# A change to a kernel

A Trainium2 kernel in Tile. Each change is traced through the code before it is run; then its result is given, and at the end why.

## The inputs

From the reference program:

~~~python
D_MODEL = 4096
BATCH = 1
SEQ = 256
DEPTH = 1
MIX_WIDTH = D_MODEL
W_A = MIX_WIDTH // 2
W_B = MIX_WIDTH - W_A
CHUNK = 128
A_HEADS = 16
A_HEAD_DIM = W_A // A_HEADS
HEAD_DIM = 128
B_HEADS = W_B // HEAD_DIM
B_KV_HEADS = 4
B_GROUP = B_HEADS // B_KV_HEADS
IDX_HEADS = 32
IDX_DIM = 128
TOPK_MAX = 256
Q_BLOCK = 128
NUM_BUCKETS = 32
MAX_DISTANCE = 128
EPS = 1e-6
NEG = -1e30
IN_SPLITS = (W_A, W_A, W_A,
             W_B, B_KV_HEADS * HEAD_DIM, B_KV_HEADS * HEAD_DIM, W_B,
             IDX_HEADS * IDX_DIM, IDX_DIM, IDX_HEADS)
N_IN = sum(IN_SPLITS)
kernel_name = "hybrid_gmlp_dsa_adaln_layer"
_first_inputs = setup_inputs
_narrow_inputs = setup_inputs
_drawn_inputs = setup_inputs
def setup_inputs(seed: int = 0) -> dict:
    key = jax.random.key(seed)
    ks = jax.random.split(key, 16)
    f = jnp.float32
    nrm = lambda k, shape: jax.random.normal(k, shape, f)
    return {
        "x": nrm(ks[0], (BATCH, SEQ, D_MODEL)),
        "c": nrm(ks[1], (BATCH, D_MODEL)),
        "w_ada": nrm(ks[2], (DEPTH, D_MODEL, 3 * D_MODEL)) * (0.5 * D_MODEL ** -0.5),
        "b_ada": nrm(ks[3], (DEPTH, 3 * D_MODEL)) * 0.01,
        "norm_g": 1.0 + 0.02 * nrm(ks[4], (DEPTH, D_MODEL)),
        "w_in": nrm(ks[5], (DEPTH, D_MODEL, N_IN)) * D_MODEL ** -0.5,
        "ln_v_g": 1.0 + 0.02 * nrm(ks[6], (DEPTH, W_A)),
        "ln_v_b": 0.02 * nrm(ks[7], (DEPTH, W_A)),
        "w_s": nrm(ks[8], (DEPTH, A_HEADS, CHUNK, CHUNK)) * (0.5 * CHUNK ** -0.5),
        "b_s": 1.0 + 0.1 * nrm(ks[9], (DEPTH, A_HEADS, CHUNK)),
        "q_norm_g": 1.0 + 0.02 * nrm(ks[10], (DEPTH, HEAD_DIM)),
        "k_norm_g": 1.0 + 0.02 * nrm(ks[11], (DEPTH, HEAD_DIM)),
        "rel_bias": 0.5 * nrm(ks[12], (NUM_BUCKETS, B_HEADS)),
        "out_norm_a_g": 1.0 + 0.02 * nrm(ks[13], (DEPTH, W_A)),
        "out_norm_b_g": 1.0 + 0.02 * nrm(ks[14], (DEPTH, W_B)),
        "w_out": nrm(ks[15], (DEPTH, MIX_WIDTH, D_MODEL)) * MIX_WIDTH ** -0.5,
    }
def setup_inputs(seed=0):
    import zlib
    import numpy as np
    out = dict(_first_inputs(seed))
    spreads = {}
    factors = {'b_ada': 4.719,
     'norm_g': 4.726,
     'ln_v_g': 8.0,
     'ln_v_b': 8.0,
     'b_s': 4.18,
     'q_norm_g': 8.0,
     'k_norm_g': 8.0,
     'out_norm_a_g': 8.0,
     'out_norm_b_g': 8.0}
    for name, (base, spread) in spreads.items():
        noise = np.random.default_rng([zlib.crc32(name.encode()), seed]).standard_normal(out[name].shape)
        drawn = base * np.exp(spread * noise) if base else spread * noise
        out[name] = __import__('jax').numpy.asarray(drawn.astype(out[name].dtype))
    for name, factor in factors.items():
        out[name] = (out[name] * factor).astype(out[name].dtype)
    return out
def setup_inputs(seed=0):
    out = dict(_narrow_inputs(seed))
    wider = {'ln_v_g': 8.08, 'ln_v_b': 8.59, 'out_norm_a_g': 4.43, 'out_norm_b_g': 4.47}
    for name, times in wider.items():
        mean = out[name].mean()
        out[name] = (mean + times * (out[name] - mean)).astype(out[name].dtype)
    return out
def setup_inputs(seed=0):
    import zlib
    import numpy as np
    out = dict(_drawn_inputs(seed))
    spreads = {}
    factors = {}
    for name, (base, spread) in spreads.items():
        noise = np.random.default_rng([zlib.crc32(name.encode()), seed]).standard_normal(out[name].shape)
        drawn = base * np.exp(spread * noise) if base else spread * noise
        out[name] = __import__('jax').numpy.asarray(drawn.astype(out[name].dtype))
    for name, factor in factors.items():
        out[name] = (out[name] * factor).astype(out[name].dtype)
    return out
~~~

## The kernel

This version passes the check below.

~~~python
import math
from contextlib import ExitStack
import concourse.bass as bass
import concourse.tile as tile
from concourse import mybir
from concourse._compat import with_exitstack
from concourse.masks import make_identity
F32 = mybir.dt.float32
F32R = mybir.dt.float32r
AF = mybir.ActivationFunctionType
OP = mybir.AluOpType
AX = mybir.AxisListType
P = 128
NT = 2
D = 4096
KC = D // P
WA = 2048
WB = 2048
O_UA, O_VA, O_GA = 0, 2048, 4096
O_QB, O_KB, O_VB, O_GB = 6144, 8192, 8704, 9216
O_QI, O_KW = 11264, 15360
HEADS, KV, GROUP = 16, 4, 4
IDX_HEADS = 32
TOPK = 64
BUCKETS = 32
MAX_DIST = 128
NB = 384
EPS = 1e-6
FILL = -(2.0 ** 127)
MARK = -1.5 * (2.0 ** 127)
NEG = -1e30
BLOCKS = [4] * 8
WBUFS = 4
LEAD = 9
AHEAD = 3
POOL_EARLY, POOL_REST = 352, 288
@with_exitstack
def layer(ctx, tc, x, c, w_ada, b_ada, norm_g, w_in, ln_v_g, ln_v_b, w_s, b_s, q_norm_g,
          k_norm_g, rel_bias, out_norm_a_g, out_norm_b_g, w_out, onehot, out):
    nc = tc.nc
    PS = bass.MemoryType.PSUM
    cp = ctx.enter_context(tc.tile_pool(name="consts", bufs=1))
    zp = ctx.enter_context(tc.tile_pool(name="z", bufs=1))
    hp = ctx.enter_context(tc.tile_pool(name="h", bufs=1))
    wp = ctx.enter_context(tc.tile_pool(name="w", bufs=WBUFS))
    sp = ctx.enter_context(tc.tile_pool(name="split", bufs=4))
    t4 = ctx.enter_context(tc.tile_pool(name="t4", bufs=5))
    s2 = ctx.enter_context(tc.tile_pool(name="s2", bufs=3))
    tiny = ctx.enter_context(tc.tile_pool(name="tiny", bufs=1))
    mm = ctx.enter_context(tc.tile_pool(name="mm", bufs=2, space=PS))
    ap = ctx.enter_context(tc.tile_pool(name="acc", bufs=1, space=PS))
    ms = ctx.enter_context(tc.tile_pool(name="ms", bufs=2, space=PS))
    dp = ctx.enter_context(tc.tile_pool(name="scratch", bufs=1, space=bass.MemoryType.DRAM))
    pending = []
    small_ones = [0]
    def after(read):
        pending.append(read)
    def flush():
        while pending:
            pending.pop(0)()
    def misc():
        while len(pending) > 1:
            pending.pop(0)()
        small_ones[0] += 1
        return ms.tile([P, 512], F32, name="ms_ps", tag="ms")
    def small(shape, name):
        return tiny.tile(shape, F32, name=name)
    x_t = x[0].rearrange("(n p) d -> p n d", p=P)
    out_t = out[0].rearrange("(n p) d -> p n d", p=P)
    w_in_t = w_in[0].rearrange("(k p) n -> p k n", p=P)
    w_out_t = w_out[0].rearrange("(k p) n -> p k n", p=P)
    w_ada_t = w_ada[0].rearrange("(k p) (s n) -> p k s n", p=P, s=3)
    ssx = small([P, NT, 4], "ssx")
    xs, xT = [], {}
    starts = [sum(BLOCKS[:b]) for b in range(len(BLOCKS))]
    def load_x(i):
        q, n = divmod(i, NT)
        xt = zp.tile([P, 1024], F32, name="xs", tag=("q0", "q1", "v3", "v2", "q3", "q2", "vb", "k")[i])
        nc.sync.dma_start(xt, x_t[:, n, q * 1024:(q + 1) * 1024])
        xs.append(xt)
        junk = t4.tile([P, 1024], F32, name="xjunk", tag="t4")
        nc.scalar.activation(junk, xt, AF.Square, accum_out=ssx[:, n, q:q + 1])
    v1 = s2.tile([P, 512], F32, name="v1", tag="s2")
    v2 = s2.tile([P, 512], F32, name="v2", tag="s2")
    columns = [(v1[0:32, :P], c[0].rearrange("(r k) -> r k", k=P)),
               (v1[32:96, :P], b_ada[0, 0:2 * D].rearrange("(r k) -> r k", k=P)),
               (v1[96:128, :P], norm_g[0].rearrange("(r k) -> r k", k=P)),
               (v2[0:16, :P], out_norm_a_g[0].rearrange("(r k) -> r k", k=P)),
               (v2[16:32, :P], out_norm_b_g[0].rearrange("(r k) -> r k", k=P)),
               (v2[32:48, :P], b_s[0]), (v2[48:49, :P], q_norm_g), (v2[49:50, :P], k_norm_g)]
    for i, (dst, src) in enumerate(columns):
        load_x(i)
        nc.sync.dma_start(dst, src)
    ident = cp.tile([P, P], F32, name="ident")
    make_identity(nc, ident)
    one = cp.tile([P, 1], F32, name="one")
    nc.vector.memset(one, 1.0)
    keep = cp.tile([P, P], F32, name="keep")
    nc.vector.memset(keep, 1.0)
    ones = cp.tile([P, P], F32R, name="ones")
    nc.scalar.activation(ones, keep, AF.Copy)
    nc.gpsimd.affine_select(keep, keep, pattern=[[1, P]], compare_op=OP.is_ge, fill=0.0,
                            base=0, channel_multiplier=-1)
    flip = cp.tile([P, P], F32, name="flip")
    nc.vector.memset(flip, 0.0)
    nc.gpsimd.affine_select(flip, flip, pattern=[[1, P]], compare_op=OP.not_equal, fill=1.0,
                            base=1 - P, channel_multiplier=1)
    mhalf = cp.tile([P, 1], F32, name="mhalf")
    nc.vector.memset(mhalf, -0.5)
    cols1 = cp.tile([P, P], F32, name="cols1")
    tp = misc()
    nc.tensor.transpose(tp[:, :P], v1[:, :P], ident)
    nc.vector.tensor_copy(cols1, tp[:, :P])
    cols2 = cp.tile([P, 50], F32, name="cols2")
    tp = misc()
    nc.tensor.transpose(tp[:, :50], v2[:50, :P], ident[:50, :50])
    nc.vector.tensor_copy(cols2, tp[:, :50])
    csil = cp.tile([P, KC], F32, name="csil")
    nc.scalar.activation(csil, cols1[:, 0:32], AF.Silu)
    b1 = cp.tile([P, KC], F32, name="b1")
    nc.vector.tensor_scalar(b1, cols1[:, 64:96], 1.0, None, op0=OP.add)
    gqk = cp.tile([P, 1], F32, name="gqk")
    nc.vector.tensor_mul(gqk, cols2[:, 48:49], cols2[:, 49:50])
    def rsqrt_mean(dst, ss, n, width, post=None):
        nc.vector.tensor_scalar(dst, ss, 1.0 / width, EPS, op0=OP.mult, op1=OP.add)
        nc.gpsimd.tensor_tensor(dst, dst, mhalf.to_broadcast([P, n]), op=OP.pow)
        if post is not None:
            nc.vector.tensor_scalar(dst, dst, post, None, op0=OP.mult)
    ada_loads = []
    for b_, nk_ in enumerate(BLOCKS):
        if b_:
            per = 4 // nk_
            ada_loads += [(k0, per, 0, 2, starts[b_] * P, nk_ * P) for k0 in range(0, KC, per)]
    ada_loads += [("norm", 1, 0, 1, 512 * g_, 1024) for g_ in range(4)]
    for i_ in range(4):
        ada_loads += [(k0, 1, 2, 1, 1024 * i_, 1024) for k0 in list(range(KC)) + [None]]
    ada_tiles = []
    def load_ada(room=None):
        if ada_loads:
            k0, per, s0, ns, d0, width = ada_loads.pop(0)
            if room:
                wt = zp.tile([P, per, ns, width], F32, name="wa", tag=room)
            else:
                wt = wp.tile([P, per, ns, width], F32, name="wa", tag="wa", bufs=2)
            if k0 == "norm":
                for a, src in enumerate((ln_v_g, ln_v_b)):
                    r = src[0:1, d0:d0 + 512]
                    nc.sync.dma_start(wt[:, 0, 0, a * 512:(a + 1) * 512],
                                      bass.AP(tensor=r.tensor, offset=r.offset, ap=[[0, P], [1, 512]]))
            elif k0 is None:
                nc.sync.dma_start(wt[0:1, 0, 0], b_ada[0:1, 2 * D + d0:2 * D + d0 + width])
            else:
                for kk in range(per):
                    nc.sync.dma_start(wt[:, kk], w_ada_t[:, k0 + kk, s0:s0 + ns, d0:d0 + width])
            ada_tiles.append((wt, room))
    def ada_gemv(ns, width):
        acc = ap.tile([P, 2, 512], F32, name="acc")
        flat = acc.rearrange("p a b -> p (a b)")
        per = 1024 // (ns * width)
        two = per == 2
        for k0 in range(0, KC, per):
            wt, room = ada_tiles.pop(0)
            for kk in range(per):
                k = k0 + kk
                src = wt[:, kk].rearrange("p s w -> p (s w)")
                dst = acc[:, k % 2] if two else flat
                if k < per:
                    nc.vector.tensor_scalar(dst, src, csil[:, k:k + 1], None, op0=OP.mult)
                else:
                    nc.vector.scalar_tensor_tensor(dst, src, csil[:, k:k + 1], dst,
                                                   op0=OP.mult, op1=OP.add)
            if not room:
                load_ada()
            yield
        return acc
    def first_ada():
        w = BLOCKS[0] * P
        acc = ap.tile([P, 2, 512], F32, name="acc")
        nc.vector.memset(acc, 0.0)
        accs = t4.tile([P, 2, 512], F32, name="accs", tag="t4")
        for k in range(KC):
            spare = k % 6 > 1
            wt = wp.tile([P, 2, w], F32, name="wa", tag="raw" if spare else "wa", bufs=WBUFS if spare else 2)
            nc.sync.dma_start(wt, w_ada_t[:, k, 0:2, 0:w])
            i = k // 2
            if k + 1 == KC:
                return accs, acc, wt
            if k % 2 == 0:
                g = 32 * (i % 4)
                for s in range(2):
                    nc.tensor.matmul(acc[g:g + 1, s, :w], csil[:, k:k + 1], wt[:, s], start=i < 4,
                                     stop=i >= KC // 2 - 4)
            elif i == 0:
                nc.vector.tensor_scalar(accs, wt, csil[:, k:k + 1], None, op0=OP.mult)
            else:
                nc.vector.scalar_tensor_tensor(accs, wt, csil[:, k:k + 1], accs, op0=OP.mult, op1=OP.add)
    def end_first_ada(accs, acc, wt):
        half = BLOCKS[0] * P // 2
        for a in (0, half):
            z = accs[:, :, a:a + half]
            nc.vector.scalar_tensor_tensor(z, wt[:, :, a:a + half], csil[:, KC - 1:KC], z, op0=OP.mult, op1=OP.add)
            nc.vector.tensor_add(z, z, acc[:, :, a:a + half])
    def turn_x(b):
        nk = BLOCKS[b]
        if b:
            xT[b] = hp.tile([P, nk, 256], F32, name=f"xT{starts[b]}", tag=f"hl{starts[b]}")
        else:
            xT[b] = zp.tile([P, nk, 256], F32, name="xT0", tag="qi5")
        tp = mm.tile([P, 2, 512], F32, name="x_ps", tag="mm").rearrange("p a b -> p (a b)")
        for j in range(nk):
            q, k = divmod(starts[b] + j, 8)
            for n in range(NT):
                nc.tensor.transpose(tp[:, j * 256 + n * P:j * 256 + (n + 1) * P],
                                    xs[2 * q + n][:, k * P:(k + 1) * P], ident)
        dst = xT[b].rearrange("p a b -> p (a b)")
        if b % 2:
            nc.vector.tensor_copy(dst, tp[:, :nk * 256])
        else:
            nc.scalar.activation(dst, tp[:, :nk * 256], AF.Copy)
    def finish_x():
        rx = small([P, NT], "rx")
        nc.vector.tensor_reduce(rx, ssx, AX.X, OP.add)
        rsqrt_mean(rx, rx, NT, float(D))
        for i in range(8):
            r = rx[:, i % NT:i % NT + 1]
            if i % 2 == 0:
                nc.vector.tensor_scalar(xs[i], xs[i], r, None, op0=OP.mult)
            else:
                nc.scalar.mul(xs[i], xs[i], r)
        turn_x(0)
    h_hi, h_lo, h_both = {}, {}, {}
    def sum_mods(b, accs):
        nk = BLOCKS[b]
        mp = misc()
        for s in range(2):
            for j in range(nk):
                nc.tensor.matmul(mp[:, s * nk + j:s * nk + j + 1], accs[:, s, j * P:(j + 1) * P],
                                 one, start=True, stop=True)
        return mp
    def mods(b, mp):
        k0, nk = starts[b], BLOCKS[b]
        md = tiny.tile([P, 2, 4], F32, name="md", tag="md", bufs=2)
        nc.vector.tensor_add(md[:, 0, :nk], mp[:, 0:nk], cols1[:, 32 + k0:32 + k0 + nk])
        nc.vector.tensor_add(md[:, 1, :nk], mp[:, nk:2 * nk], b1[:, k0:k0 + nk])
        nc.vector.tensor_mul(md[:, 1, :nk], md[:, 1, :nk], cols1[:, 96 + k0:96 + k0 + nk])
        return md
    def modulate(b, md, j, dst):
        for i in (j, j + 1):
            nc.scalar.activation(dst[:, i - j], xT[b][:, i], AF.Identity, scale=md[:, 1, i:i + 1],
                                 bias=md[:, 0, i:i + 1])
    def side_by_side(b, hts):
        both = s2.tile([P, BLOCKS[b], 2, 64], F32R, name="both", tag="s2")
        for i, ht in enumerate(hts):
            j = slice(2 * i, 2 * i + 2)
            nc.scalar.activation(both[:, j, 0], ht[:, :, 64:P], AF.Copy)
            nc.vector.tensor_sub(both[:, j, 1], ht[:, :, 64:P], both[:, j, 0].bitcast(F32))
        for j in range(BLOCKS[b]):
            h_both[starts[b] + j] = both[:, j].rearrange("p a b -> p (a b)")
    def keep_h(b, hh, hl):
        for j in range(BLOCKS[b]):
            h_hi[starts[b] + j] = hh[:, j]
            h_lo[starts[b] + j] = hl[:, j]
    def first_h(sums):
        end_first_ada(*sums)
        accs, nk = sums[0], BLOCKS[0]
        mps = []
        for j in range(0, nk, 2):
            mp = misc()
            for s in range(2):
                for i in range(2):
                    nc.tensor.matmul(mp[:, 2 * s + i:2 * s + i + 1], accs[:, s, (j + i) * P:(j + i + 1) * P],
                                     one, start=True, stop=True)
            mps.append(mp)
        pool_cols[0] = 512
        split(0)
        split(1)
        pool_cols[0] = POOL_EARLY
        hh = hp.tile([P, nk, 256], F32R, name="hh0")
        hts = []
        md = tiny.tile([P, 2, 4], F32, name="md", tag="md", bufs=2)
        hl = hp.tile([P, nk, 256], F32R, name="hl0", tag="hl0")
        for j, mp in zip(range(0, nk, 2), mps):
            c = slice(j, j + 2)
            nc.vector.tensor_add(md[:, 1, c], mp[:, 2:4], b1[:, c])
            nc.vector.tensor_mul(md[:, 1, c], md[:, 1, c], cols1[:, 96 + j:98 + j])
            nc.vector.tensor_add(md[:, 0, c], mp[:, 0:2], cols1[:, 32 + j:34 + j])
            modulate(0, md, j, hh[:, c])
            hts.append(s2.tile([P, 2, 256], F32, name="ht", tag="s2"))
            for i in (j, j + 1):
                nc.vector.tensor_scalar(hts[-1][:, i - j], xT[0][:, i], md[:, 1, i:i + 1], md[:, 0, i:i + 1],
                                        op0=OP.mult, op1=OP.add)
            nc.vector.tensor_sub(hl[:, c], hts[-1], hh[:, c].bitcast(F32))
        keep_h(0, hh, hl)
        return hts
    def all_h():
        for b in range(1, len(BLOCKS)):
            acc = yield from ada_gemv(2, BLOCKS[b] * P)
            accs = t4.tile([P, 2, 512], F32, name="accs", tag="t4")
            nc.scalar.activation(accs, acc, AF.Copy)
            later(7, make_h(b, accs), 7)
            yield
    def make_h(b, accs):
        k0, nk = starts[b], BLOCKS[b]
        mp = sum_mods(b, accs)
        box = []
        after(lambda: box.append(mods(b, mp)))
        yield
        if not box:
            flush()
        md = box[0]
        hh = hp.tile([P, nk, 256], F32R, name=f"hh{k0}")
        hts, hl = [], None
        for j in range(0, nk, 2):
            modulate(b, md, j, hh[:, j:j + 2])
            yield
            hts.append(s2.tile([P, 2, 256], F32, name="ht", tag="s2"))
            modulate(b, md, j, hts[-1])
            yield
        hl = hp.tile([P, nk, 256], F32R, name=f"hl{k0}", tag=f"hl{k0}")
        for j in range(0, nk, 2):
            nc.gpsimd.tensor_sub(hl[:, j], hts[j // 2][:, 0], hh[:, j].bitcast(F32))
            nc.vector.tensor_sub(hl[:, j + 1], hts[j // 2][:, 1], hh[:, j + 1].bitcast(F32))
            if j + 2 == nk:
                h_both.clear()
                side_by_side(b, hts)
                keep_h(b, hh, hl)
            yield
    beside = []
    pool_cols = [POOL_EARLY]
    def later(steps, gen, tiles, after=0, first=False):
        b = [gen, steps / tiles, -after * steps / tiles]
        beside.insert(0, b) if first else beside.append(b)
        return b
    def tick():
        small_ones[0] = 0
        for b in list(beside):
            b[2] += b[1]
        for b in list(beside):
            if small_ones[0] > 1:
                break
            again = False
            while b[2] >= 1.0:
                b[2] -= 1.0
                if again:
                    flush()
                again = True
                if next(b[0], "end") == "end":
                    beside.remove(b)
                    break
    def finish(*which):
        for b in which or list(beside):
            flush()
            for _ in b[0]:
                flush()
            if b in beside:
                beside.remove(b)
    visits = []
    stream = []
    def visit(src, parts, ks, c0, w, read, packed=False, before=None):
        v = dict(src=src, parts=parts, ks=ks, c0=c0, w=w, read=read, packed=packed, before=before)
        visits.append(v)
        for i in range(0, len(ks), 2):
            stream.append((v, i))
    raws = {}
    def load_w(t):
        if t >= len(stream) or t in raws:
            return
        v, i = stream[t]
        nk, w, c0 = min(2, len(v["ks"]) - i), v["w"], v["c0"]
        raw = wp.tile([P, 2, 512], F32, name="raw")
        raw = raw[:, :nk]
        nc.sync.dma_start(raw[:, :, :w], v["src"][:, v["ks"][i]:v["ks"][i] + nk, c0:c0 + w])
        raws[t] = raw
    halves = {}
    def split(t):
        raw, w = raws.pop(t), stream[t][0]["w"]
        nk = raw.shape[1]
        hi = [sp.tile([P, 512], F32R, name="whi") for _ in range(nk)]
        lo = [sp.tile([P, 512], F32R, name="wlo") for _ in range(nk)]
        for kk in range(nk):
            nc.scalar.activation(hi[kk][:, :w], raw[:, kk, :w], AF.Copy)
        left = nk * pool_cols[0] * w // 1024 * 2
        for kk in range(nk):
            cut = w - min(left, w)
            left -= w - cut
            if cut:
                nc.vector.tensor_sub(lo[kk][:, :cut], raw[:, kk, :cut], hi[kk][:, :cut].bitcast(F32))
            if cut < w:
                nc.gpsimd.tensor_sub(lo[kk][:, cut:w], raw[:, kk, cut:w], hi[kk][:, cut:w].bitcast(F32))
        halves[t] = hi, lo
    def multiply(t):
        v, i = stream[t]
        hi, lo = halves.pop(t)
        if i == 0:
            if v is visits[-1]:
                v["ps"] = [misc() for _ in range(NT)]
            else:
                both = mm.tile([P, NT, 512], F32, name="mm_ps", tag="mm")
                v["all"], v["ps"] = both, [both[:, n] for n in range(NT)]
        (ah, al), w, ks = v["parts"], v["w"], v["ks"][i:i + len(hi)]
        def half(a, k, n):
            return a[k][:, n * P:(n + 1) * P]
        todo = []
        for k, b in zip(ks, hi):
            if v["packed"]:
                todo += [(0, h_both[k], b), (1, half(ah, k, 1), b), (1, half(al, k, 1), b)]
            else:
                todo += [(n, half(a, k, n), b) for a in (ah, al) for n in range(NT)]
        for k, b in zip(ks, lo):
            todo += [(n, h_both[k] if v["packed"] and n == 0 else half(ah, k, n), b) for n in range(NT)]
        if t + 1 == len(stream):
            todo.sort(key=lambda x: x[0])
        ends = {n: max(j for j, x in enumerate(todo) if x[0] == n) for n in range(NT)}
        begun = set() if i == 0 else {0, 1}
        for j, (n, a, b) in enumerate(todo):
            nc.tensor.matmul(v["ps"][n][:, :w], a, b[:, :w], start=n not in begun,
                             stop=i + len(hi) == len(v["ks"]) and j == ends[n])
            begun.add(n)
    reads = []
    def step(t):
        due = [v for u, v in reads if u <= t]
        del reads[:len(due)]
        if t not in halves:
            split(t)
        flush()
        for v in due:
            v["read"](v)
        v, i = stream[t]
        if i == 0 and v["before"]:
            v["before"]()
        tick()
        multiply(t)
        if i + 2 >= len(v["ks"]):
            reads.append((t + 2, v))
    groups = {}
    early = []
    def add_group(name, c0, w):
        early.append((c0, w, [(name, 0, w)]))
    add_group("kw", O_KW, 160)
    for g in range(8):
        add_group(f"qi{g}", O_QI + 512 * g, 512)
    for g in range(4):
        add_group(f"v{g}", O_VA + 512 * g, 512)
    for g in range(4):
        groups[f"u{g}"] = t4.tile([P, NT, 512], F32, name=f"u{g}", tag="t4")
        early.append((O_UA + 512 * g, 512, [(f"u{g}", 0, 512)]))
    for g in range(4):
        add_group(f"q{g}", O_QB + 512 * g, 512)
    add_group("k", O_KB, 512)
    add_group("vb", O_VB, 512)
    rb_d = dp.tile([HEADS, NB], F32, name="rb_d")
    yb = {}
    ix = {}
    norms = {}
    def indexer():
        t = t4.tile([P, 1024], F32, name="ix", tag="t4")
        kiT, mask = t[:, :256], t[:, 640:]
        score = [t[:, 256:384], t[:, 384:640]]
        ix.update(mask=mask, score=score)
        rbt = cp.tile([BUCKETS, HEADS], F32, name="rbt")
        nc.sync.dma_start(rbt, rel_bias)
        oh = s2.tile([BUCKETS, 512], F32, name="oh", tag="s2")
        nc.sync.dma_start(oh[:, :NB], onehot)
        yield
        yield
        tb = misc()
        nc.tensor.matmul(tb[:HEADS, :NB], rbt, oh[:, :NB], start=True, stop=True)
        def read():
            rbs = s2.tile([HEADS, 512], F32, name="rbs", tag="s2")
            nc.vector.tensor_copy(rbs[:, :NB], tb[:HEADS, :NB])
            nc.sync.dma_start(rb_d, rbs[:, :NB])
        after(read)
        yield
        kw = groups["kw"]
        wi = small([P, NT, IDX_HEADS], "wi")
        fold = cp.tile([P, 64], F32, name="fold")
        nc.vector.tensor_add(fold, flip[:, :64], flip[:, 64:])
        tp = misc()
        for n in range(NT):
            nc.tensor.transpose(tp[:, n * P:(n + 1) * P], kw[:, n, :P], ident)
        after(lambda: nc.vector.tensor_copy(kiT, tp[:, :256]))
        tw = misc()
        for n in range(NT):
            nc.tensor.matmul(tw[:, n * IDX_HEADS:(n + 1) * IDX_HEADS], flip, kw[:, n, P:160],
                             start=True, stop=True)
        after(lambda: nc.vector.tensor_scalar(wi.rearrange("p a b -> p (a b)"), tw[:, :NT * IDX_HEADS],
                                              IDX_HEADS ** -0.5 * P ** -0.5, None, op0=OP.mult))
        yield
        def turn(g, n):
            tp = misc()
            q = 64 * (n + 1)
            for hh in range(4):
                z = groups[f"qi{g}"][:, n, hh * P:(hh + 1) * P]
                if n:
                    nc.tensor.transpose(tp[:, hh * P:(hh + 1) * P], z, flip)
                else:
                    nc.tensor.matmul(tp[:, hh * q:(hh + 1) * q], z, fold, start=True, stop=True)
            box = []
            def read():
                box.append(s2.tile([P, 512], F32, name="qit", tag="s2"))
                nc.scalar.activation(box[0][:, :4 * q], tp[:, :4 * q], AF.Copy)
            after(read)
            return box
        def weigh(g, n, qt):
            S = P * (n + 1)
            q = 64 * (n + 1)
            per = 512 // S
            sc = score[n][:q]
            for h0 in range(0, 4, per):
                dots = misc()
                for a in range(per):
                    nc.tensor.matmul(dots[:q, a * S:(a + 1) * S], qt[:, (h0 + a) * q:(h0 + a + 1) * q],
                                     kiT[:, :S], start=True, stop=True)
                def read(dots=dots, h0=h0):
                    r = s2.tile([P, 512], F32, name="rel", tag="s2")
                    nc.scalar.activation(r[:q], dots[:q], AF.Relu)
                    for a in range(per):
                        hd = g * 4 + h0 + a
                        ws = wi[:q, n, hd:hd + 1]
                        if hd == 0:
                            nc.vector.tensor_scalar(sc, r[:q, :S], ws, None, op0=OP.mult)
                        else:
                            nc.vector.scalar_tensor_tensor(sc, r[:q, a * S:(a + 1) * S], ws, sc,
                                                           op0=OP.mult, op1=OP.add)
                after(read)
        for g in range(8):
            for n in range(NT):
                qt = turn(g, n)
                yield
                if not qt:
                    flush()
                weigh(g, n, qt[0])
                yield
    ssa = small([P, NT, 4], "ssa")
    ssb = small([P, NT, 4], "ssb")
    def sum_squares(dst, z, g):
        for n in range(NT):
            j = s2.tile([P, 512], F32, name="junk", tag="s2")
            nc.scalar.activation(j, z[:, n], AF.Square, accum_out=dst[:, n, g:g + 1])
    def rms(ss, name):
        r = small([P, NT], name)
        nc.vector.tensor_reduce(r, ss, AX.X, OP.add)
        rsqrt_mean(r, r, NT, float(WA))
        return r
    def attend():
        mask, score = ix["mask"], ix["score"]
        def choose():
            for n in range(NT):
                S = P * (n + 1)
                q = 64 * (n + 1)
                whole = mask[:, :P] if n == 0 else mask[:, P:]
                sc, m = score[n][:q], whole[:q]
                nc.gpsimd.affine_select(sc, sc, pattern=[[-1, S]], compare_op=OP.is_ge, fill=FILL,
                                        base=n * P + P - 1, channel_multiplier=-1)
                if n == 0:
                    nc.gpsimd.memset(whole[q:], 0.0)
                yield
                mx = small([P, 8], f"mx{n}")[:q]
                for i in range(TOPK // 8):
                    nc.vector.max(mx, sc)
                    nc.vector.match_replace(out=sc, in_to_replace=mx, in_values=sc, imm_value=MARK)
                    if i % 2:
                        yield
                nc.vector.tensor_scalar(m, sc, MARK, None, op0=OP.is_equal)
                nc.vector.tensor_scalar(m, m, 1.0, -NEG, op0=OP.subtract, op1=OP.mult)
                yield
                nc.gpsimd.affine_select(whole, whole, pattern=[[-1, S]], compare_op=OP.is_ge, fill=NEG,
                                        base=n * P + P - 1, channel_multiplier=-1)
        ssq = small([P, NT, HEADS], "ssq")
        ssk = small([P, NT, KV], "ssk")
        def squares():
            for n in range(NT):
                for g in range(-1, 4):
                    z = groups["k" if g < 0 else f"q{g}"][:, n]
                    for h in range(4):
                        j = s2.tile([P, P], F32, name="junk", tag="s2")
                        nc.scalar.activation(j, z[:, h * P:(h + 1) * P], AF.Square, accum_out=(
                            ssk[:, n, h:h + 1] if g < 0 else ssq[:, n, 4 * g + h:4 * g + h + 1]))
                    yield
        both = squares()
        for _ in choose():
            next(both, None)
            yield
        for _ in both:
            yield
        rk = small([P, NT * KV], "rk")
        rsqrt_mean(rk, ssk.rearrange("p a b -> p (a b)"), NT * KV, float(P))
        yield
        rq = small([P, NT * HEADS], "rq")
        for j in range(0, NT * HEADS, 8):
            rsqrt_mean(rq[:, j:j + 8], ssq.rearrange("p a b -> p (a b)")[:, j:j + 8], 8, float(P))
            yield
        tq = misc()
        nc.tensor.matmul(tq[:, :NT * HEADS], flip, rq, start=True, stop=True)
        after(lambda: nc.vector.tensor_scalar(rq, tq[:, :NT * HEADS], P ** -0.5, None, op0=OP.mult))
        kT = zp.tile([P, KV, 256], F32, name="kT", tag="qi0")
        for n in range(NT):
            for h in range(KV):
                kk = groups["k"][:, n, h * P:(h + 1) * P]
                nc.vector.tensor_scalar(kk, kk, rk[:, n * KV + h:n * KV + h + 1], None, op0=OP.mult)
            yield
        yield
        for h in range(0, KV, 2):
            tp = misc()
            for a in range(2):
                for n in range(NT):
                    nc.tensor.transpose(tp[:, a * 256 + n * P:a * 256 + (n + 1) * P],
                                        groups["k"][:, n, (h + a) * P:(h + a + 1) * P], ident)
            after(lambda h=h, tp=tp: nc.vector.tensor_scalar(
                kT[:, h:h + 2].rearrange("p a b -> p (a b)"), tp, gqk[:, 0:1], None, op0=OP.mult))
            yield
        room, bias = {}, {}
        room[-1] = zp.tile([P, 1024], F32, name="wk", tag="qi3")
        spans = [slice(n * P, n * P + P * (n + 1)) for n in range(NT)]
        def turn_q(g, n):
            tp = misc()
            for hh in range(4):
                nc.tensor.transpose(tp[:, hh * P:(hh + 1) * P], groups[f"q{g}"][:, n, hh * P:(hh + 1) * P],
                                    flip)
            after(lambda: nc.scalar.activation(groups[f"q{g}"][:, n], tp, AF.Copy))
        def load_bias(h):
            row = rb_d[h:h + 1, :]
            bias[h] = room[h - 1][:, 0:256]
            nc.sync.dma_start(bias[h], bass.AP(tensor=row.tensor, offset=row.offset, ap=[[1, P], [1, 256]]))
        def logits(h):
            g, hh = divmod(h, 4)
            room[h] = zp.tile([P, 1024], F32, name="wk", tag=f"qi{1 + h % 3}")
            T, TM, L = bias.pop(h), room[h][:, 256:640], room[h][:, 640:1024]
            nc.gpsimd.tensor_add(TM[:, :P], T[:, P:], mask[:, :P])
            nc.gpsimd.tensor_add(TM[:, P:], T, mask[:, P:])
            lg = misc()
            for n, a in enumerate(spans):
                nc.tensor.matmul(lg[:, a], groups[f"q{g}"][:, n, hh * P:(hh + 1) * P], kT[:, g, :P * (n + 1)],
                                 start=True, stop=True)
            def read():
                st = tiny.tile([P, 3 * NT], F32, name="st", tag="st", bufs=3)
                for n, a in enumerate(spans):
                    nc.vector.scalar_tensor_tensor(L[:, a], lg[:, a], rq[:, n * HEADS + h:n * HEADS + h + 1],
                                                   TM[:, a], op0=OP.mult, op1=OP.add)
                for n, a in enumerate(spans):
                    nc.vector.tensor_reduce(st[:, n:n + 1], L[:, a], AX.X, OP.max, negate=True)
                room[h, "st"] = st
            after(read)
        def exponentials(h):
            st, L = room[h, "st"], room[h][:, 640:1024]
            for n, a in enumerate(spans):
                nc.scalar.activation(L[:, a], L[:, a], AF.Exp, bias=st[:, n:n + 1], accum_out=st[:, 2 + n:3 + n])
        def normalise(h):
            st, L = room.pop((h, "st")), room[h][:, 640:1024]
            nc.vector.reciprocal(st[:, 4:6], st[:, 2:4])
            for n, a in enumerate(spans):
                nc.vector.tensor_scalar(L[:, a], L[:, a], st[:, 4 + n:5 + n], None, op0=OP.mult)
        def turn_p(h):
            tp = misc()
            for i in range(3):
                nc.tensor.transpose(tp[:, i * P:(i + 1) * P], room[h][:, 640 + i * P:640 + (i + 1) * P], flip)
            after(lambda: nc.scalar.activation(room[h][:, 256:640], tp[:, :NB], AF.Copy))
        def apply(h):
            g, hh = divmod(h, 4)
            pT = room.pop(h)[:, 256:640]
            vv = [groups["vb"][:, n, g * P:(g + 1) * P] for n in range(NT)]
            o = misc()
            nc.tensor.matmul(o[:, :P], pT[:, :P], vv[0], start=True, stop=True)
            nc.tensor.matmul(o[:, P:2 * P], pT[:, P:2 * P], vv[0], start=True, stop=False)
            nc.tensor.matmul(o[:, P:2 * P], pT[:, 2 * P:3 * P], vv[1], start=False, stop=True)
            def read():
                nc.scalar.activation(groups[f"q{g}"][:, :, hh * P:(hh + 1) * P],
                                     o[:, :NT * P].rearrange("p (n d) -> p n d", n=NT), AF.Copy)
                if hh == 3:
                    yb[g] = groups[f"q{g}"]
                    sum_squares(ssb, yb[g], g)
            after(read)
        for n in range(NT):
            turn_q(0, n)
        load_bias(0)
        yield
        for h in range(HEADS + 2):
            if h < HEADS:
                logits(h)
            if h + 1 < HEADS:
                load_bias(h + 1)
            if 1 <= h <= HEADS:
                normalise(h - 1)
            yield
            if h >= 2:
                apply(h - 2)
            if h % 4 == 3 and h + 1 < HEADS:
                turn_q(h // 4 + 1, 0)
            yield
            if h < HEADS:
                exponentials(h)
            if 1 <= h <= HEADS:
                turn_p(h - 1)
            if h % 4 == 3 and h + 1 < HEADS:
                turn_q(h // 4 + 1, 1)
            yield
        flush()
        norms["b"] = rms(ssb, "rb")
    def norm_v():
        stats = small([P, NT, 4, 6], "stats")
        for g in range(4):
            z = groups[f"v{g}"]
            nc.scalar.activation(z, z, AF.Gelu_apprx_tanh)
            for n in range(NT):
                nc.vector.bn_stats(stats[:, n, g], z[:, n])
            yield
        mv = small([P, NT, 2], "mv")
        for n in range(NT):
            nc.vector.bn_aggr(mv[:, n], stats[:, n].rearrange("p a b -> p (a b)"))
        rv = small([P, NT], "rv")
        nc.vector.tensor_scalar(rv, mv[:, :, 1], EPS, None, op0=OP.add)
        nc.gpsimd.tensor_tensor(rv, rv, mhalf.to_broadcast([P, NT]), op=OP.pow)
        for g in range(4):
            z = groups[f"v{g}"]
            rows = ada_tiles.pop(0)[0][:, 0, 0]
            lg, lb = rows[:, :512], rows[:, 512:]
            for n in range(NT):
                nc.vector.scalar_tensor_tensor(z[:, n], z[:, n], mv[:, n, 0:1], lg,
                                               op0=OP.subtract, op1=OP.mult)
            yield
            for n in range(NT):
                nc.vector.scalar_tensor_tensor(z[:, n], z[:, n], rv[:, n:n + 1], lb,
                                               op0=OP.mult, op1=OP.add)
            load_ada()
            yield
        begin_gates()
    every = list(range(KC))
    def add_to(parts, first):
        def read(v):
            (name, _, w), = parts
            if name not in groups:
                groups[name] = zp.tile([P, NT, w], F32, name=name, tag=name)
            z, p = groups[name], v["all"][:, :, :w]
            if first:
                nc.scalar.activation(z, p, AF.Copy)
            else:
                nc.vector.tensor_add(z, z, p)
        return read
    mixed_order, others = early[:1], early[9:]
    for i in range(8):
        n_others = round((i + 0.5) * 11 / 8)
        mixed_order += others[len(mixed_order) - 1 - i:n_others] + [early[1 + i]]
    mixed_order += others[n_others:]
    for b, nk in enumerate(BLOCKS):
        for c0, w, parts in (early if b + 1 == len(BLOCKS) else mixed_order):
            visit(w_in_t, (h_hi, h_lo), list(range(starts[b], starts[b] + nk)), c0, w, add_to(parts, b == 0),
                  packed=parts[0][0].startswith("qi"))
    n_early = len(stream)
    def mix(g):
        z = groups[f"v{g}"]
        wr = s2.tile([P, 4, P], F32, name="wsr", tag="s2")
        nc.sync.dma_start(wr, w_s[0, 4 * g:4 * g + 4].rearrange("h t s -> t h s"))
        u = groups[f"u{g}"]
        nc.scalar.activation(u, u, AF.Gelu_apprx_tanh)
        yield
        yield
        tp = misc()
        for hh in range(4):
            nc.tensor.transpose(tp[:, hh * P:(hh + 1) * P], wr[:, hh], ident)
        wT = s2.tile([P, 4, P], F32, name="wsT", tag="s2")
        after(lambda: nc.vector.tensor_mul(wT, tp.rearrange("p (h t) -> p h t", h=4),
                                           keep[:, None, :].to_broadcast([P, 4, P])))
        yield
        yield
        for h0 in range(0, 4, 2):
            m = misc()
            for a in range(2):
                hc = slice((h0 + a) * P, (h0 + a + 1) * P)
                mv_ = m[:, a * 256:(a + 1) * 256].rearrange("p (n c) -> p n c", n=NT)
                nc.tensor.matmul(mv_, wT[:, h0 + a], z[:, :, hc], start=True, stop=True)
            def read(m=m, h0=h0):
                for a in range(2):
                    hc = slice((h0 + a) * P, (h0 + a + 1) * P)
                    mv_ = m[:, a * 256:(a + 1) * 256].rearrange("p (n c) -> p n c", n=NT)
                    h = 4 * g + h0 + a
                    nc.vector.scalar_tensor_tensor(z[:, :, hc], mv_, cols2[:, 32 + h:33 + h], u[:, :, hc],
                                                   op0=OP.add, op1=OP.mult)
            after(read)
        yield
    def mixes():
        for g in range(4):
            yield from mix(g)
            if g:
                sum_squares(ssa, groups[f"v{g - 1}"], g - 1)
        yield
        sum_squares(ssa, groups["v3"], 3)
        yield
        norms["a"] = rms(ssa, "ra")
    y_hi, y_lo = {}, {}
    def gate_visits(c0, ztag, ltag, before, gcol, kbase):
        def reader(g):
            def read(v):
                r = before()
                z = groups[f"{ztag}{g}"]
                sg = t4.tile([P, NT, 512], F32, name="sg", tag="t4")
                nc.scalar.activation(sg, v["all"], AF.Silu)
                later(4, turn_y(z, sg, r, g, ztag, ltag, gcol, kbase), 4, 1, first=True)
            return read
        for g in range(4):
            visit(w_in_t, (h_hi, h_lo), every, c0 + 512 * g, 512, reader(g))
    def turn_y(z, sg, r, g, ztag, ltag, gcol, kbase):
        for n in range(NT):
            nc.vector.scalar_tensor_tensor(z[:, n], z[:, n], r[:, n:n + 1], sg[:, n], op0=OP.mult, op1=OP.mult)
        yield
        yield
        tps = []
        for j0 in range(0, 4, 2):
            tp = misc()
            for a in range(2):
                for n in range(NT):
                    nc.tensor.transpose(tp[:, a * 256 + n * P:a * 256 + (n + 1) * P],
                                        z[:, n, (j0 + a) * P:(j0 + a + 1) * P], ident)
            tps.append(tp)
            if len(tps) == 1:
                after(lambda: None)
        def halve():
            yh = zp.tile([P, 4, 256], F32R, name=f"yh{kbase}_{g}", tag=f"{ztag}{g}")
            yl = zp.tile([P, 4, 256], F32R, name=f"yl{kbase}_{g}", tag=ltag(g))
            src = [tps[j // 2][:, (j % 2) * 256:(j % 2 + 1) * 256] for j in range(4)]
            gc = [cols2[:, gcol + 4 * g + j:gcol + 4 * g + j + 1] for j in range(4)]
            for j in range(4):
                nc.scalar.mul(yh[:, j], src[j], gc[j])
            for j in range(4):
                nc.vector.scalar_tensor_tensor(yl[:, j], src[j], gc[j], yh[:, j].bitcast(F32),
                                               op0=OP.mult, op1=OP.subtract)
                y_hi[kbase + 4 * g + j] = yh[:, j]
                y_lo[kbase + 4 * g + j] = yl[:, j]
        after(halve)
        yield
    gates = {}
    def make_gate(i):
        acc = yield from ada_gemv(1, 1024)
        tag = ("t4", "k", "vb", "t4")[i]
        accs = (t4 if tag == "t4" else zp).tile([P, 2, 512], F32, name="accs", tag=tag)
        nc.scalar.activation(accs, acc, AF.Copy)
        yield
        fl = accs.rearrange("p a b -> p (a b)")
        nc.vector.tensor_add(fl[0:1], fl[0:1], ada_tiles.pop(0)[0][0:1, 0, 0])
        load_ada()
        yield
        for a in range(2):
            hi = s2.tile([P, 512], F32R, name="ghi", tag="s2")
            lo = s2.tile([P, 512], F32R, name="glo", tag="s2")
            nc.scalar.activation(hi, accs[:, a], AF.Copy)
            nc.gpsimd.tensor_sub(lo, accs[:, a], hi.bitcast(F32))
            yield
            m = misc()
            nc.tensor.matmul(m, ones, hi, start=True, stop=False)
            nc.tensor.matmul(m, ones, lo, start=False, stop=True)
            def read(m=m, a=a):
                nc.scalar.activation(accs[:, a], m, AF.Copy)
                gates[2 * i + a] = accs[:, a]
            after(read)
        yield
    GATE_STEPS = 4 * 37
    def all_gates():
        for i in range(4):
            yield from make_gate(i)
    def branch_a():
        finish(mixed)
        return norms["a"]
    def branch_b():
        finish(att)
        return norms["b"]
    gate_visits(O_GA, "v", lambda g: f"qi{4 + g}", branch_a, 0, 0)
    gate_visits(O_GB, "q", lambda g: f"qi{g}", branch_b, 16, 16)
    def out_visits():
        def visit_of(g):
            box = []
            def before():
                box.append(t4.tile([P, NT, 512], F32, name="xres", tag="t4"))
                nc.sync.dma_start(box[0], x_t[:, :, 512 * g:512 * (g + 1)])
            def read(v):
                while g not in gates:
                    next(gat[0])
                    flush()
                for n in range(NT):
                    t = s2.tile([P, 512], F32, name="yt", tag="s2")
                    nc.vector.tensor_mul(t, v["ps"][n], gates[g])
                    (nc.vector if g == 7 and n else nc.gpsimd).tensor_add(t, t, box[0][:, n])
                    nc.sync.dma_start(out_t[:, n, 512 * g:512 * (g + 1)], t)
            visit(w_out_t, (y_hi, y_lo), every, 512 * g, 512, read, before=before)
        for g in range(8):
            visit_of(g)
    out_visits()
    per_chunk = [len(early) * -(-nk // 2) for nk in BLOCKS]
    at = [sum(per_chunk[:b]) for b in range(len(BLOCKS))]
    hs = all_h()
    steps, owed = 0, 0.0
    until = [0]
    for v, _ in stream[:n_early]:
        until.append(until[-1] + (10 if v["packed"] else 12) * (v["w"] + 32))
    def pace(t):
        nonlocal steps, owed
        cols = until[t + 1] - until[t]
        owed += max([((KC + 1) * b - steps) * cols / max(until[max(at[b] - LEAD, 0)] - until[t], cols)
                     for b in range(1, len(BLOCKS)) if (KC + 1) * b > steps] + [0.0])
        while owed >= 1.0:
            owed -= 1.0
            steps += 1
            next(hs, None)
    last = at[-1]
    per = per_chunk[-1] // len(early)
    start = {}
    def at_tile(t, begin):
        start.setdefault(t, []).append(begin)
    att = mixed = gat = None
    def begin_attend():
        nonlocal att
        att = later(77, attend(), 79)
    def begin_mixes():
        nonlocal mixed
        mixed = later(28, mixes(), 21)
    def begin_gates():
        nonlocal gat
        gat = later(GATE_STEPS, all_gates(), 234)
    at_tile(last + 7, lambda: later(36, indexer(), n_early - last - 8))
    at_tile(last + 13 * per + 2, lambda: later(13, norm_v(), 12))
    at_tile(last + 20 * per + 1, begin_mixes)
    at_tile(n_early, begin_attend)
    finish_x()
    for b in range(1, len(BLOCKS)):
        turn_x(b)
    sums = first_ada()
    for t in range(AHEAD):
        load_w(t)
    load_ada()
    load_ada()
    with tc.manual_schedule():
        hts = first_h(sums)
        for t in range(len(stream)):
            for begin in start.get(t, ()):
                begin()
            load_w(t + AHEAD)
            if t < last:
                pace(t)
            elif t == last:
                pool_cols[0] = POOL_REST
            step(t)
            if t == 1:
                side_by_side(0, hts)
            elif t == 2:
                for room in ("q2", "q3", "k", "vb"):
                    load_ada(room)
        for _, v in reads:
            v["read"](v)
_INS = ['x', 'c', 'w_ada', 'b_ada', 'norm_g', 'w_in', 'ln_v_g', 'ln_v_b', 'w_s', 'b_s', 'q_norm_g',
        'k_norm_g', 'rel_bias', 'out_norm_a_g', 'out_norm_b_g', 'w_out']
_OUTS = [((1, 256, 4096), 'float32')]
def _bucket_onehot():
    import numpy as np
    n = np.maximum(255 - np.arange(NB), 0)
    half = BUCKETS // 2
    nf = np.maximum(n, 1).astype(np.float32)
    big = half + (np.log(nf / np.float32(half)) / np.float32(math.log(MAX_DIST / half))
                  * np.float32(BUCKETS - half)).astype(np.int32)
    bucket = np.where(n < half, n, np.minimum(big, BUCKETS - 1))
    return (np.arange(BUCKETS)[:, None] == bucket[None, :]).astype(np.float32)
def kernel(**inputs):
    import numpy as _np
    import concourse.bacc as _bacc
    import concourse.tile as _tile
    from concourse import mybir as _mybir
    from concourse.bass_utils import run_bass_kernel_spmd as _run
    nc = _bacc.Bacc("TRN2", target_bir_lowering=False, num_devices=1)
    arrays, args = {}, []
    for name in _INS + ['onehot']:
        a = _bucket_onehot() if name == 'onehot' else _np.ascontiguousarray(inputs[name])
        arrays[f"in_{name}_dram"] = a
        args.append(nc.dram_tensor(f"in_{name}_dram", a.shape, _mybir.dt.from_np(a.dtype),
                                   kind="ExternalInput").ap())
    for i, (shape, dtype) in enumerate(_OUTS):
        dt = _mybir.dt.from_np(_np.dtype(dtype))
        args.append(nc.dram_tensor(f"out_{i}_dram", shape, dt, kind="ExternalOutput").ap())
    with _tile.TileContext(nc) as tc:
        layer(tc, *args)
    r = _run(nc, [arrays], core_ids=[0])
    got = tuple(r.results[0][f"out_{i}_dram"] for i in range(len(_OUTS)))
    return got[0]
~~~

## The check

Each version is built for the chip and then run in the instruction-level simulator with its race detector on. The run must end, and the outputs must be finite and agree with the reference within bounds. A version can fail by a data race, a semaphore race, a deadlock, NaN or inf, wrong values, a read of memory that it has not written, or a refusal by the build. The simulator fills memory that was never written with NaN and refuses most reads of bytes that still belong to an earlier tile. Tile gives a tile its slot at its first write; tiles of one tag take their slots in the order in which the code first writes them, while other ready work may be reordered; a deadlock over slots is found when the kernel is built.

## Change 1, to the kernel above

~~~diff
--- before.py
+++ after.py
@@ -590,15 +590,15 @@
         for j in range(0, NT * HEADS, 8):
             rsqrt_mean(rq[:, j:j + 8], ssq.rearrange("p a b -> p (a b)")[:, j:j + 8], 8, float(P))
             yield
-        tq = misc()
-        nc.tensor.matmul(tq[:, :NT * HEADS], flip, rq, start=True, stop=True)
-        after(lambda: nc.vector.tensor_scalar(rq, tq[:, :NT * HEADS], P ** -0.5, None, op0=OP.mult))
         kT = zp.tile([P, KV, 256], F32, name="kT", tag="qi0")
         for n in range(NT):
             for h in range(KV):
                 kk = groups["k"][:, n, h * P:(h + 1) * P]
                 nc.vector.tensor_scalar(kk, kk, rk[:, n * KV + h:n * KV + h + 1], None, op0=OP.mult)
             yield
+        tq = misc()
+        nc.tensor.matmul(tq[:, :NT * HEADS], flip, rq, start=True, stop=True)
+        after(lambda: nc.vector.tensor_scalar(rq, tq[:, :NT * HEADS], P ** -0.5, None, op0=OP.mult))
         yield
         for h in range(0, KV, 2):
             tp = misc()
@@ -913,7 +913,7 @@
         mixed = later(28, mixes(), 21)
     def begin_gates():
         nonlocal gat
-        gat = later(GATE_STEPS, all_gates(), 234)
+        gat = later(GATE_STEPS, all_gates(), 222, 50)
     at_tile(last + 7, lambda: later(36, indexer(), n_early - last - 8))
     at_tile(last + 13 * per + 2, lambda: later(13, norm_v(), 12))
     at_tile(last + 20 * per + 1, begin_mixes)
~~~

### Trace

1. Inventory. Hunk 1 moves three lines in `attend()`: the allocation of `tq` (tag `ms`, 2 PSUM slots), the `flip` matmul reading `rq`, and the deferred in-place scaling of `rq`. They now follow the loop that scales `groups["k"]`. Hunk 2 changes `later(GATE_STEPS, all_gates(), 234)` to `later(GATE_STEPS, all_gates(), 222, 50)`. This alters when `make_gate` takes `t4`, `k`, `vb`, `s2`, `acc` and `ms` slots.

2. Hunk 1: is `rq` complete before the matmul? Four `rsqrt_mean` calls cover columns 0..31, all earlier in the generator. The k scaling touches `rk` and `groups["k"]` only, and `kT` is first written later. The operands are unchanged: fp32 SBUF inputs and 32 PSUM columns.

3. Hunk 1: is `rq` scaled before `logits(0)` reads it? After the `yield`, `misc()` pops while `len(pending) > 1`, and each `step` calls `flush()`. The scaling is appended before both `kT` reads and before the `logits` read, and pops are first in, first out. With at most one pending read at each `misc()`, the second slot's reader is already emitted. Hunk 1 closes.

4. Tile numbers for hunk 2. `early` has 1+8+4+4+4+1+1 = 23 entries. Each block of 4 gives 2 stream entries per visit, hence 46 per block, `last` = 322 and `n_early` = 368. Eight gate visits of 16 take 368..495. Eight output visits take 496..623: g=6 is 592..607, g=7 is 608..623.

5. When does `begin_gates` run? `norm_v` starts at 350 at rate 13/12. It has 4+8 = 12 yields, and the 13th resume calls `begin_gates`. Twelve ticks give 361, or slightly later where the indexer's two `misc()` calls break the tick. Take B of about 362; it cannot be before 361, bar rounding.

6. Steps in a gate. `ada_gemv(1, 1024)` has per=1 and yields 32 times. Resume 33 copies into `accs`, 34 adds the bias row, 35 makes hi/lo for a=0, 36 takes `misc()` for a=0, and 37 takes `misc()` for a=1. That is 37 per gate, 148 in all, agreeing with `GATE_STEPS`. Gates 6 and 7 take their PSUM tiles at resumes 147 and 148.

7. Old pace: 148/234 = 0.632 per tick from 362 ends near tile 596, before 608. New pace: 148/222 = 0.667 with a starting credit of -50*0.667 = -33.3. First resume is near 413, and the last would be near 362+50+222 = 634, beyond the stream's end at 624.

8. Do the forced resumes rescue it? `while g not in gates: next(gat[0])` runs in output reads, at last tile + 2. g=0 at 513 needs 36 resumes and about 67 exist. g=2 at 545 needs 73, about 88 exist. g=4 at 577 needs 110, and about 110 exist, so a few may be forced. g=5 at 593 needs 111, already there. Nothing before 608 asks for gate 6.

9. At tile 608 the count is about (608-362)*0.667-33.3 = 131, plus a few forced: well short of 147. Reaching 147 by then would need B near 339, before `norm_v` starts.

10. What happens to the `ms` tag at 608? `multiply(608)` has i == 0 and `v is visits[-1]`, so `v["ps"] = [misc() for _ in range(NT)]` takes both `ms` slots. They accumulate over tiles 608..623, and are read only in g=7's `read`, after the loop (`for _, v in reads`). These tiles are not in `pending`, so no `misc()` releases them.

11. At step 609 the read of g=6 is due (607+2). `6 not in gates`, so it resumes the generator about 15 times. Resume 147 does `m = misc()` and `nc.tensor.matmul(m, ones, hi, ...)`. That first write needs an `ms` slot while both belong to visit 7.

12. Can another order of ready work free one? Slot release needs `tensor_mul(t, v["ps"][n], gates[g])` with g=7. `gates[7]` is `accs[:, 1]`, written from the `m` of resume 148, which follows resume 147's `m` in the same tag. So the slot waits for the read, the read for gate 7, and gate 7 for the slot. Visit 7's remaining matmuls are also coded behind `m`. The cycle is closed on every schedule.

13. Other gate slots: `k` and `vb` are taken later than before, after `attend()` is finished by `branch_b`. The `t4` tile for gate 3 comes at resume 144, during the forced run at 609; sg tiles are released by then, but the `ms` cycle needs no `t4` shortage anyway.

14. Weighing: hunk 1 is ordered by the `pending` queue. Hunk 2 pushes the last gate's two PSUM broadcasts behind the tile where the final visit takes both `ms` slots. Forecast: a deadlock over slots, met when the kernel is built.

Verdict before the run: it deadlocks (chance of passing: 3 in 100).

### Result

The version deadlocked.

~~~text
DeadlockException: Deadlock detected!
Tile ms_ps_17396 (needed by I-17397, InstMatmult from kernel.py::848) is waiting for a slot of tag 'ms' of pool 'ms' (bufs=2); all of that tag's slots are held by ms_ps_17333, ms_ps_17334.
Tile glo_17400 (needed by I-17402, InstTensorTensor from kernel.py::845) is waiting for a slot of tag 's2' of pool 's2' (bufs=3); all of that tag's slots are held by ghi_17392, ghi_17399, glo_17393.
If the tiles on a line above must be live at the same time, raise bufs= for their tag or give some of them another tag.
  line 975, in kernel: with _tile.TileContext(nc) as tc:
~~~

## Trying a fix

Steps 10 to 12 found it: ms_ps_17333 and ms_ps_17334 are the last visit's pair, and ms_ps_17396 is gate 6's broadcast, first written by I-17397. The s2 line follows: glo_17400 waits behind ghi_17392 and glo_17393. With the 50-tile delay, 222 must shrink so that the gates end before 608.

~~~diff
--- before.py
+++ after.py
@@ -914,5 +914,5 @@
     def begin_gates():
         nonlocal gat
-        gat = later(GATE_STEPS, all_gates(), 222, 50)
+        gat = later(GATE_STEPS, all_gates(), 184, 50)
     at_tile(last + 7, lambda: later(36, indexer(), n_early - last - 8))
     at_tile(last + 13 * per + 2, lambda: later(13, norm_v(), 12))
~~~

The 50-tile delay stays; 50 + 184 = 234 restores the passing version's end, near 596, before the last visit takes both ms slots. At 148/184 = 0.804 per tile about 81, 107 and 132 resumes exist at 513, 545 and 577, against 36, 73 and 110 needed. The k and vb tiles come near 499 and 545, after attend() ends. The risk is a t4 or s2 slot met in a new order, and it looks small. Chance of passing: 92 in 100.

The patched version passed the check.

The run confirms that 148 resumes spread over 184 ticks after the 50-tile wait pass the check; the patched version was not run on a chip. The patch cures the fault, because resumes 147 and 148 now come before tile 608. It keeps the late start and gives up the gentler rate of 222. Hunk 1 passed together with it, but no run tested that hunk alone.

## Why change 1 failed

A tile's first write waits while all slots of its tag are held, and it waits for ever when the holders' last reader needs a value that comes from the waiting tile or from a tile of the same tag behind it. The message gives the first half, and the order of `multiply`, `read` and `make_gate` gives the second. Before the change, 234 ticks without a delay put both broadcasts of the last gate ahead of tile 608.

On a chip. The build stops while the instructions are being ordered, so no program exists and nothing reaches a chip.

The trace in hindsight. The forecast was right. Steps 9 to 12 decided it and hold. With B at 362, the recount gives 46 entries per block, 37 resumes per gate and 16 forced resumes up to resume 147, within step 11's "about 15 times". Step 12 named the `ms` cycle but not the s2 line, which follows from the same blocked matmul. The patched version keeps hunk 1's moved `rq` matmul and passes, which agrees with step 3.

To carry over. When the pace or delay of a background generator changes, compute where its last first write of each shared tag falls, and compare that with the place where other code takes every slot of that tag while the reader that frees them waits for the generator's result.
